# A change to a kernel

A Trainium2 kernel in raw Bass. Each change is traced through the code before it is run; then its result is given, and at the end why.

## The inputs

From the reference program:

~~~python
D_MODEL = 1024
BATCH = 1
SEQ = 256
DEPTH = 2
GRID_W = 64
CTX_LEN = 256
N_MIXERS = 2
N_HEADS = 16
HEAD_DIM = D_MODEL // N_HEADS
NA_KH = 8
NA_KW = 16
NA_QCB = NA_KW
NA_KCB = 2 * NA_KW
WA_KV_HEADS = 4
WA_GROUPS = N_HEADS // WA_KV_HEADS
WA_WINDOW = 128
WA_BLOCK = 128
D_FF = 2816
FFN_RES = 0.5
ROPE_BASE = 10000.0
N_MOD = 9
ALPHA = (2 * DEPTH) ** 0.25
BETA = (8 * DEPTH) ** -0.25
LN_EPS = 1e-5
NEG_INF = -1e30
N_NA_LAYERS = (DEPTH + 1) // 2
N_WA_LAYERS = DEPTH // 2
EPS = 1e-6
FFN_DIM = 1408
Q_BLOCK = 128
SB_HEADS = 4
SB_HEAD_DIM = 64
SB_WIDTH = SB_HEADS * SB_HEAD_DIM
ML_HEADS = 4
ML_HEAD_DIM = 128
ML_WIDTH = ML_HEADS * ML_HEAD_DIM
ML_CHUNK = 128
ML_CONV = 4
ML_FORGET_BIAS_LO = 3.0
ML_FORGET_BIAS_HI = 6.0
MLA_HEADS = 4
MLA_NOPE = 64
MLA_ROPE = 32
MLA_QK = MLA_NOPE + MLA_ROPE
MLA_V = 64
MLA_WIDTH = MLA_HEADS * MLA_V
MLA_Q_RANK = 256
MLA_KV_RANK = 128
ROPE_THETA = 10000.0
N_BRANCH = 3
N_IN = sum(w for _, w in SEGMENTS)
_drawn_inputs = setup_inputs
def setup_inputs(seed=0):
    out = dict(first_inputs(seed))
    for name, value in second_inputs(seed + 1).items():
        if name != "x":
            out[name + "_2"] = value
    return out
def setup_inputs(seed=0):
    import zlib
    import numpy as np
    out = dict(_drawn_inputs(seed))
    spreads = {}
    factors = {'b_mod': 4.81,
     'na_rpb': 8.0,
     'wa_sinks': 8.0,
     'ffn1_norm_2': 4.368,
     'mix_norm_2': 3.165,
     'ml_conv_b_2': 50.69,
     'ml_out_norm_2': 7.252,
     'mla_q_norm_2': 8.0,
     'mla_kv_norm_2': 8.0,
     'mla_q_gain_2': 8.0,
     'mla_k_gain_2': 8.0,
     'ffn2_norm_2': 5.486}
    for name, (base, spread) in spreads.items():
        noise = np.random.default_rng([zlib.crc32(name.encode()), seed]).standard_normal(out[name].shape)
        drawn = base * np.exp(spread * noise) if base else spread * noise
        out[name] = __import__('jax').numpy.asarray(drawn.astype(out[name].dtype))
    for name, factor in factors.items():
        out[name] = (out[name] * factor).astype(out[name].dtype)
    return out
~~~

## The kernel

This version passes the check below. Parts that the changes do not touch are left out, as marked.

~~~python
from contextlib import ExitStack
import numpy as np
import concourse.bass as bass
from concourse import mybir
P = 128
D = 1024
KC = D // P
S = 256
T2 = 2 * S
FF = 2816
HALF = FF // 2
FC = HALF // P
FF2 = 1408
NH = 16
HD = 64
GRID_W = 64
# ... lines 17 to 22 left out
START_CHUNKS = 2 * KC
# ... lines 24 to 26 left out
QK = 96
# ... lines 28 to 38 left out
    def up(self, label=None):
        self.n += 1
        if label is not None:
            self.book[(self.name, label)] = self.n
        return self.sem, 1
    def here(self):
        return self.sem, self.n
    def at(self, *label):
        label = label[0] if len(label) == 1 else label
        if (self.name, label) not in self.book:
            self.book.setdefault("missing", set()).add((self.name, label))
        return self.sem, self.book.get((self.name, label), 1)
def columns(*widths):
    at, out = 0, {}
# ... lines 53 to 58 left out
CONSTW, N_CONSTW = columns(("rope_cos", S), ("rope_sin", S))
# ... lines 60 to 63 left out
VEC2, N_VEC2 = columns(("ffn1_norm", KC), ("mix_norm", KC), ("ffn2_norm", KC), ("b_sbq", 2), ("b_sbk", 2),
                       ("b_mlqk", 8), ("b_mlo", 4), ("b_cq", 2), ("b_ckv", 1), ("b_kr", 1), ("b_gates", 24),
                       ("conv_w", 32), ("conv_b", 8), ("ml_gain", 4), ("q_norm", 2), ("kv_norm", 1),
                       ("q_gain", 1), ("k_gain", 1))
# ... lines 68 to 73 left out
        at, n = cols[name]
# ... lines 75 to 128 left out
    phases = {}
    def ffn(name, arrays, at, halves):
        for half in range(halves):
# ... lines 132 to 152 left out
    for ph in phases.values():
        ph.u0 = u
        u += ph.n
    return phases
def build(nc, A, book):
    phases = plan()
# ... lines 159 to 161 left out
    def sb(name, shape, dt=F32, scope=ctx):
        return scope.enter_context(nc.sbuf_tensor(name, shape, dt))
# ... lines 164 to 167 left out
    banks = ctx.enter_context(nc.psum_tensor("banks", [P, 8, 512], F32))
    raw = [sb(f"raw{i}", [P, FC * 256]) for i in range(2)]
    whi = [sb(f"whi{i}", [P, FC * 256], F32R) for i in range(2)]
    wlo = [sb(f"wlo{i}", [P, FC * 256], F32R) for i in range(2)]
    h = sb("h", [P, KC, T2])
    squares = sb("squares", [P, 2, T2])
    sums = sb("sums", [P, 2, T2])
    scaled = sb("scaled", [P, 2, T2])
    full_u = sb("full_u", [P, 2, T2])
    rstd = sb("rstd", [P, T2])
    var = sums[:, 0]
    k1 = sb("k1", [P, N_CONST1])
    small = sb("small", [P, 160])
    v2 = sb("v2", [P, 2, N_VEC2])
    vX1 = sb("vX1", [P, KC])
    vX0 = sb("vX0", [P, KC])
# ... lines 184 to 190 left out
    vS1 = sb("vS1", [P, 7, KC, 2], scope=block1)
    vS0 = sb("vS0", [P, 7, KC, 2], scope=block1)
# ... lines 193 to 195 left out
    uhi = sb("uhi", [P, KC, T2], F32R, scope=block1)
    ulo = sb("ulo", [P, KC, T2], F32R, scope=block1)
# ... lines 198 to 200 left out
    fhi = sb("fhi", [P, FC, T2], F32R, scope=ffn1_mem)
    flo = sb("flo", [P, FC, T2], F32R, scope=ffn1_mem)
# ... lines 203 to 255 left out
    def c(name):
        table, cols = next((t, n) for t, n in ((k1, CONST1), (window_tables, CONSTW), (k2, CONST2)) if name in n)
        at, n = cols[name]
        return table[:, at:at + n]
    def vec2(l, name, k=0, n=1):
        at = VEC2[name][0] + k
# ... lines 262 to 266 left out
    product = sem("product_done")
    evicted = sem("product_evicted")
# ... lines 269 to 284 left out
    f_silu, f_hi, f_split = sem("ffn_silu_done"), sem("ffn_hidden_hi_done"), sem("ffn_hidden_split_done")
    PE_, ACT_, DVE_, POOL_ = tally("pe_step"), tally("act_step"), tally("dve_step"), tally("pool_step")
    f_scaled, f_full = sem("ffn_gate_scaled"), sem("ffn_hidden_done")
    vec2_loaded = sem("block2_vectors_loaded")
# ... lines 289 to 299 left out
    def split_hi(act, u, it=None, early=False):
        if u >= n_units or (it is None and u in split_early and not early):
            return
        act.wait_ge(landed[u % 2], plus(16 * (u // 2 + 1), 16, it))
        if u >= 2:
            act.wait_ge(product, plus(2 * (u - 1), 4, it))
        act.copy(whi[u % 2][:, 0:unit_size[u]], raw[u % 2][:, 0:unit_size[u]]).then_inc(hi_done, 1)
    def split_lo(dve, u, it=None, early=False):
        if u >= n_units or (it is None and u in split_early and not early):
            return
        n = unit_size[u]
        dve.wait_ge(hi_done, plus(u + 1, 2, it))
        dve.tensor_tensor(wlo[u % 2][:, 0:n], raw[u % 2][:, 0:n], whi[u % 2][:, 0:n].bitcast(F32),
                          ALU.subtract).then_inc(lo_done, 1)
# ... lines 314 to 316 left out
    def split_hi_piece(act, u, piece):
        a = split_piece(u, piece)
        if piece == 0:
            act.wait_ge(landed[u % 2], 16 * (u // 2 + 1))
            act.wait_ge(product, 2 * (u - 1))
        ins = act.copy(whi[u % 2][:, a], raw[u % 2][:, a])
        if piece:
            ins.then_inc(hi_done, 1)
        else:
            ins.then_inc(*ACT_.up(("first half hi", u)))
    def split_lo_piece(dve, u, piece):
        a = split_piece(u, piece)
        if piece:
            dve.wait_ge(hi_done, u + 1)
        else:
            dve.wait_ge(*ACT_.at("first half hi", u))
        ins = dve.tensor_tensor(wlo[u % 2][:, a], raw[u % 2][:, a], whi[u % 2][:, a].bitcast(F32), ALU.subtract)
        if piece:
            ins.then_inc(lo_done, 1)
        else:
            ins.then_inc(*DVE_.up(("first half lo", u)))
    def split_lo_half(dve, u, piece):
        a = split_piece(u, piece)
        dve.wait_ge(hi_done, u + 1)
        ins = dve.tensor_tensor(wlo[u % 2][:, a], raw[u % 2][:, a], whi[u % 2][:, a].bitcast(F32), ALU.subtract)
        if piece:
# ... lines 343 to 350 stand in the diff
        if pairs:
            with e.Fori(0, pairs) as it:
                for j in range(2):
                    one(ph.u0 + first + j, 2 * it + (first + j), it)
        for i in range(first + 2 * pairs, ph.n):
            one(ph.u0 + i, i, None)
    def start_unit(pe, u, it=None, per=2):
        pe.wait_ge(lo_done, plus(u + 1, per, it))
        if u >= 2:
            pe.wait_ge(evicted, plus(u - 1, per, it))
    def bank(u, half):
        return 2 * (u % 2) + half
    def cols(t, u, k, a, b):
        return t[u % 2][:, k * 256 + a:k * 256 + b]
    def feature_major(pe, u, half, chunks, x_hi, x_lo, T, out=None, arrived=None):
        out = banks[:, bank(u, half), 0:T] if out is None else out
        for n, k in enumerate(chunks):
            if arrived is not None:
                pe.wait_ge(*arrived(k))
            w_hi, w_lo = cols(whi, u, k, half * P, half * P + P), cols(wlo, u, k, half * P, half * P + P)
# ... lines 371 to 374 left out
    def chunk_product(pe, u, half, k, x_hi, x_lo, T):
        out = banks[:, bank(u, half), 0:T]
        w_hi, w_lo = cols(whi, u, k, half * P, half * P + P), cols(wlo, u, k, half * P, half * P + P)
# ... lines 378 to 381 left out
    def part_product(pe, u, half, k, x_hi, x_lo, part, start, stop):
        a, b = PARTS[part]
        out = banks[:, bank(u, half), a:b]
        w_hi, w_lo = cols(whi, u, k, half * P, half * P + P), cols(wlo, u, k, half * P, half * P + P)
# ... lines 386 to 398 left out
        for cc in range(4, KC):
# ... lines 400 to 405 left out
        for bank_, summed, last, ready, name in (
                (4 + 2 * part, sums[:, 0, a:b], h[:, KC - 1, a:b], h_ready(s, KC - 1, part), "mean"),
                (5 + 2 * part, sums[:, 1, a:b], squares[:, (KC - 1) % 2, a:b], ACT_.at("sq", s, KC - 1, part), "means")):
# ... lines 409 to 426 left out
    def first_two_units_pe(pe, ph, s):
        u0, u1 = ph.u0, ph.u0 + 1
        first_latents_pe(pe, u0, s)
        start_unit(pe, u1)
        for half in range(2):
            part_unit(pe, u1, half, KC, uhi, ulo, 0)
        for k in range(KC):
            pe.wait_ge(*DVE_.at("u", s, k, 1))
            for half in range(2):
                mm = part_product(pe, u0, half, k, uhi, ulo, 1, k == 0, k == KC - 1)
                if k == KC - 1:
# ... lines 438 to 445 stand in the diff
            for v in (u,):
                for half in range(2):
                    out = banks[:, bank(v, half), 0:T]
                    w_hi, w_lo = (cols(t, v, k, half * P, half * P + P) for t in (whi, wlo))
                    pe.matmul(out, w_hi, x_hi[:, k, 0:T], start=(k == 0), stop=False)
                    pe.matmul(out, w_hi, x_lo[:, k, 0:T], start=False, stop=False)
                    mm = pe.matmul(out, w_lo, x_hi[:, k, 0:T], start=False, stop=(k == KC - 1))
                    if k == KC - 1:
                        mm.then_inc(product, 1)
            if s == 7 and k >= SQUARES_BEHIND:
                square_mean_pe(pe, k - SQUARES_BEHIND)
        if s == 7:
            for k in range(KC - SQUARES_BEHIND, KC):
                square_mean_pe(pe, k)
# ... lines 460 to 470 left out
    MOD_FIRST = {"L0.ffn0.in0": 16, "L0.ffn0.out0": 32, "L0.ffn0.in1": 44, "L0.q": 60, "L0.k": 64, "L0.ffn1.in0": 72,
# ... lines 472 to 474 left out
    def mod_load(pool, n, it=None):
# ... lines 476 to 478 left out
    def mod_loads(pool, name):
        first = MOD_FIRST[name]
        count = 2 * KC if ".in" in name else KC // 2 if name == "L0.q" else 4 * MODS_PER_UNIT[name]
        if first == START_CHUNKS:
            for n in range(first, first + 2):
                mod_load(pool, n)
            first, count = first + 2, count - 2
# ... lines 486 to 488 left out
    def mod_products(dve, n, it=None, source=None, ready=None):
        source_of_start = source is not None
        source = mod_slot[:, n % 2] if source is None else source
        ready = (mod_landed[n % 2], plus(16 * ((n - START_CHUNKS) // 2 + 1), 32, it)) if ready is None else ready
# ... lines 493 to 503 left out
        def chunk(n):
            i = n % START_SLOTS
            if n >= START_SLOTS:
                sp.wait_ge(*PE_.at("scale column", n - START_SLOTS))
            sp.dma_start(scale_start[:, i], A["w_mod_scale"][n]).then_inc(scale_landed[i], 16)
            if n >= START_SLOTS:
                sp.wait_ge(mod_done, 2 * (n - START_SLOTS + 1))
            sp.dma_start(shift_start[:, i], A["w_mod"][n]).then_inc(shift_landed[i], 16)
# ... lines 512 to 543 left out
        def chunk(u, k):
            for half in range(2):
                out = banks[:, bank(u, half), :]
                w_hi, w_lo = (cols(t, u, k, half * P, half * P + P) for t in (whi, wlo))
                pe.matmul(out, w_hi, uhi[:, k, :], start=(k == 0), stop=False)
                pe.matmul(out, w_hi, ulo[:, k, :], start=False, stop=False)
                mm = pe.matmul(out, w_lo, uhi[:, k, :], start=False, stop=(k == KC - 1))
                if k == KC - 1:
                    mm.then_inc(product, 1)
# ... lines 553 to 567 left out
        at = VEC1["b_mod"][0] + n
# ... lines 569 to 602 left out
        first, last = chunks[0] * KC, (chunks[-1] + 1) * KC
        mv = mods[:].rearrange("p l m v -> p (l m) v")[:, first:last]
        at = VEC1["b_mod"][0]
        bias = v1[:, at + first:at + last].rearrange("p (m o) -> p m o", o=1)
# ... lines 607 to 647 left out
        for cc in range(KC):
# ... lines 649 to 656 left out
        for cc in ccs:
# ... lines 658 to 661 left out
    def sums_pool(pool, s, T, source, mean):
        for cc in range(KC - 1):
            if mean:
                pool.wait_ge(*source(cc))
                if cc == 0:
                    pool.tensor_copy(sums[:, 0, 0:T], h[:, 0, 0:T]).then_inc(*POOL_.up(("sum", s, cc)))
                else:
                    pool.wait_ge(*POOL_.at("sum", s, cc - 1))
                    pool.tensor_tensor(sums[:, 0, 0:T], sums[:, 0, 0:T], h[:, cc, 0:T], ALU.add)\
                        .then_inc(*POOL_.up(("sum", s, cc)))
            pool.wait_ge(*ACT_.at("sq", s, cc))
            if cc == 0:
                pool.tensor_copy(sums[:, 1, 0:T], squares[:, 0, 0:T]).then_inc(*POOL_.up(("sq sum", s, cc)))
            else:
# ... lines 676 to 717 stand in the diff
            if ready is not None:
                act.wait_ge(*ready(cc))
            x = h[:, cc] if src is None else src(cc)
            chunk_input_act(act, s, T, cc, scale, shift, x_hi, x)
    def chunk_input_act(act, s, T, cc, scale, shift, x_hi, x):
        for kind, a, b in kinds(T):
            args = dict(scale=scale(cc, kind)) | ({} if shift is None else dict(bias=shift(cc, kind)))
            act.activation(x_hi[:, cc, a:b], x[:, a:b], ACT.Identity, **args)\
                .then_inc(*ACT_.up(("u hi", s, cc)))
        if shift is None:
            return
        if cc >= 2:
            act.wait_ge(*DVE_.at("u", s, cc - 2))
        act.activation(full_u[:, cc % 2, 0:S], x[:, 0:S], ACT.Identity, scale=scale(cc, 0),
                       bias=shift(cc, 0)).then_inc(*ACT_.up(("full", s, cc)))
    def full_ctx_pool(pool, s):
        for cc in range(KC):
# ... lines 735 to 743 left out
    def low_dve(dve, s, T, cc, x_hi, x_lo):
        dve.wait_ge(*ACT_.at("full", s, cc))
        if T == T2:
            dve.wait_ge(*POOL_.at("full", s, cc))
        dve.tensor_tensor(x_lo[:, cc, 0:T], full_u[:, cc % 2, 0:T], x_hi[:, cc, 0:T].bitcast(F32),
                          ALU.subtract).then_inc(*DVE_.up(("u", s, cc)))
# ... lines 750 to 760 left out
        for cc in range(KC):
# ... lines 762 to 768 left out
    def last_evicted(ph):
        return lambda cc: (DVE_.at("half of last unit", ph.u0) if cc == KC - 2 else (evicted, ph.u0 + cc // 2 + 1))
# ... lines 771 to 779 left out
        u, half = out_of(s).u0 + cc // 2, cc % 2
# ... lines 781 to 785 left out
        ins = dve.scalar_tensor_tensor(h[:, cc, a:b], banks[:, bank(u, half), a:b], gated_by(cc, part),
                                       h[:, cc, a:b], ALU.mult, ALU.add)
# ... lines 788 to 797 left out
        dve.tensor_scalar(var[:, a:b], var[:, a:b], 0.0, None, ALU.max).then_inc(*DVE_.up(("var", s, part)))
# ... lines 799 to 815 left out
        u0 = out_of(s).u0
        split_lo(dve, u0 + 3)
        for cc in range(4, KC):
# ... lines 819 to 821 left out
        for cc in range(4):
# ... lines 823 to 827 left out
        for cc in range(2):
# ... lines 829 to 853 left out
        for cc in range(5, KC):
# ... lines 855 to 872 left out
        for cc in ccs:
# ... lines 874 to 927 left out
        u0 = out_of(s).u0
# ... lines 929 to 936 left out
        for cc in (4, 5, 6):
# ... lines 938 to 942 left out
        for cc in range(2):
# ... lines 944 to 948 left out
        for cc in range(3, KC):
# ... lines 950 to 961 left out
        for cc in ccs:
# ... lines 963 to 965 left out
        before = None if cc <= 4 else part
        pool.wait_ge(*h_ready(s, cc, part))
        if cc == 0:
            pool.tensor_copy(sums[:, 0, a:b], h[:, 0, a:b]).then_inc(*POOL_.up(("sum", s, cc, part)))
# ... lines 970 to 987 left out
    def norm_in_parts_pool(pool, s):
        for cc in range(4):
            part_sums_pool(pool, s, cc, None)
        for cc in (4, 5, 6):
            part_sums_pool(pool, s, cc, 0)
        part_sums_pool(pool, s, 4, 1)
        for cc in range(KC):
# ... lines 995 to 999 left out
        for cc in range(KC):
            part_full_pool(pool, s, cc, 1)
        T = T2 if s < 4 else S
        for cc in range(KC):
            for part in range(T // S):
                pool.wait_ge(*ACT_.at("u hi", s, cc, part))
                pool.wait_ge(*POOL_.at("full", s, cc, part))
            pool.tensor_scalar(h[:, cc, 0:T], h[:, cc, 0:T], gA[:, s - 1, cc:cc + 1],
                               bA[:, s - 1, cc:cc + 1], ALU.mult, ALU.add).then_inc(*POOL_.up(("h", s, cc)))
    def scale1(s):
        return lambda cc, kind: vS1[:, s, cc, kind:kind + 1]
# ... lines 1011 to 1038 stand in the diff
        act.activation(u2hi[:, cc, 0:S], h[:, cc, 0:S], ACT.Identity, scale=vec2(l, name, cc))\
            .then_inc(*ACT_.up(("u hi", s, cc)))
    def folded_lo_dve(dve, s, cc):
        l, name = FOLDED[s]
        dve.wait_ge(*ACT_.at("u hi", s, cc))
        dve.scalar_tensor_tensor(u2lo[:, cc, 0:S], h[:, cc, 0:S], vec2(l, name, cc),
                                 u2hi[:, cc, 0:S].bitcast(F32), ALU.mult, ALU.subtract)\
            .then_inc(*DVE_.up(("u", s, cc)))
# ... lines 1047 to 1055 left out
    def first_z_units_pe(pe, l, s):
        u0 = phases[f"M{l}.z"].u0
        for u, x_hi, x_lo, ready in ((u0, yhi, ylo, "first"), (u0 + 1, u2hi, u2lo, "u")):
            start_unit(pe, u)
            for k in range(KC):
                pe.wait_ge(*DVE_.at(ready, s, k))
                for half in range(2):
                    mm = chunk_product(pe, u, half, k, x_hi, x_lo, S)
# ... lines 1064 to 1070 stand in the diff
            dve.wait_ge(product, 2 * u0 + half + 1)
# ... lines 1072 to 1113 stand in the diff
            if cc == 5:
                first_z_dve(dve, l)
            if cc < KC:
                if cc >= 4:
# ... lines 1118 to 1125 left out
        for cc in range(KC):
# ... lines 1127 to 1131 left out
    seen, at = {}, 0
    for name, ph in phases.items():
# ... lines 1134 to 1138 left out
    folded_seen, at = {}, 0
    for name in ("M0.ffn0.in0", "M0.ffn1.in0", "M1.ffn0.in0", "M1.ffn1.in0"):
        folded_seen[name] = at
        at += phases[name].n
    def folded_in_act(act, name, s, buf):
# ... lines 1144 to 1166 stand in the diff
            dve.tensor_tensor(buf["a"][:, u % 2, 0:S], banks[:, bank(u, 0), 0:S], rstd[:, 0:S], ALU.mult)                .then_inc(f_scaled, 1)
            dve.wait_ge(product, plus(2 * u + 2, 4, it))
            dve.tensor_tensor(buf["full"][:, u % 2, 0:S], banks[:, bank(u, 1), 0:S], rstd[:, 0:S], ALU.mult)                .then_inc(evicted, 1)
            if u == ph.u0 and s != 7:
                split_lo(dve, u + 2)
            dve.wait_ge(evicted, plus(u + 1, 2, it))
            dve.wait_ge(f_silu, plus(f + 1, 2, it))
            dve.tensor_tensor(buf["full"][:, u % 2, 0:S], buf["a"][:, u % 2, 0:S], buf["full"][:, u % 2, 0:S],
                              ALU.mult).then_inc(f_full, 1)
            if it is not None or ph.u0 < u < ph.u0 + ph.n - 1:
                split_lo(dve, u + 2, it)
# ... lines 1178 to 1204 stand in the diff
            if u >= 2:
                act.wait_ge(evicted, plus(u - 1, 2, it))
            act.activation(buf["a"][:, u % 2, 0:T], banks[:, bank(u, 0), 0:T], ACT.Silu).then_inc(f_silu, 1)
            if T == S and (it is not None or u + 1 < ph.u0 + ph.n):
# ... lines 1209 to 1219 stand in the diff
            dve.wait_ge(f_silu, plus(f + 1, 2, it))
            if f >= 2:
                dve.wait_ge(f_split, plus(f - 1, 2, it))
            dve.tensor_tensor(buf["full"][:, u % 2, 0:T], buf["a"][:, u % 2, 0:T], banks[:, bank(u, 1), 0:T],
# ... lines 1224 to 1226 left out
            dve.wait_ge(f_hi, plus(f + 1, 2, it))
            dve.tensor_tensor(buf["lo"][:, i, 0:T], buf["full"][:, u % 2, 0:T],
                              buf["hi"][:, i, 0:T].bitcast(F32), ALU.subtract).then_inc(f_split, 1)
# ... lines 1230 to 1236 stand in the diff
        for i in range(ph.n if s is None else 2):
            start_unit(pe, ph.u0 + i)
            for half in range(2):
# ... lines 1240 to 1244 left out
    def out_pe(pe, name, T, x_hi, x_lo, arrived, s=None):
        ph = phases[name]
# ... lines 1247 to 1259 left out
    def out_act(act, name, s=None, T=None):
        ph = phases[name]
        if name not in ("M0.wo", "M1.wo"):
            split_hi(act, ph.u0 + 1)
        for i in range(ph.n):
# ... lines 1265 to 1268 left out
            if s in FOLDED or s in FIRST_FOLDED:
# ... lines 1270 to 1277 left out
                if i == ph.n - 1 and s in FIRST_FOLDED:
                    split_hi_piece(act, TAKES[s].u0 + 1, 0)
                    split_hi_piece(act, TAKES[s].u0 + 1, 1)
                elif i == ph.n - 1:
# ... lines 1282 to 1296 stand in the diff
            u = ph.u0 + i
            if i or name not in ("M0.wo", "M1.wo"):
                split_lo(dve, u + 1)
# ... lines 1300 to 1305 stand in the diff
                if ready is not None:
                    dve.wait_ge(*ready(cc))
                for kind, a, b in kinds(T):
                    ins = dve.scalar_tensor_tensor(h[:, cc, a:b], banks[:, bank(u, half), a:b], gated_by(cc, kind),
# ... lines 1310 to 1333 left out
    def gate1(s):
        return lambda cc, kind: vG[:, s, cc, kind:kind + 1]
    def block1_ffn(engine, e, tag, s, T):
        after = dict(s=s + 1, T=T)
        if engine == "pe":
# ... lines 1339 to 1346 stand in the diff
                if half and T == T2:
                    norm_in_parts_act(e, s + 1)
                else:
                    out_act(e, f"{tag}.out{half}", **(after if half else {}))
        if engine == "dve":
            for half in range(2):
# ... lines 1353 to 1359 stand in the diff
                    mod_loads(e, f"{tag}.{part}")
            if T == T2:
                if s == 3:
# ... lines 1363 to 1396 left out
                    p0, a = tile["at"]
# ... lines 1398 to 1486 left out
                dve.tensor_tensor(y_lo[:, t["chunk"], 0:w], banks[:, 6 + t["group"] % 2, 0:w],
                                  y_hi[:, t["chunk"], 0:w].bitcast(F32), ALU.subtract)\
# ... lines 1489 to 1504 left out
                    tiles[-1]["added ready"] = POOL_.at("bias", hd, t) if t < 2 else None
# ... lines 1506 to 1525 left out
        for what, T in (("q", Tq), ("k", T2)):
# ... lines 1527 to 1545 left out
        ph = phases[f"{tag}.v"]
# ... lines 1547 to 1574 left out
        for what, T, dst, scale in (("q", Tq, qT, -HD ** -0.5), ("k", T2, kT, 1.0)):
# ... lines 1576 to 1591 left out
        ph = phases[f"{tag}.v"]
# ... lines 1593 to 1628 left out
        ph = phases[f"{tag}.v"]
# ... lines 1630 to 1669 left out
                    pool.tensor_tensor(bias, mask, bias, ALU.subtract).then_inc(*POOL_.up(("bias", 2 * ck + side, t)))
# ... lines 1671 to 1682 left out
    LF, CUM, FTOT, R_, M_, RMAX, NEGM, EXPARG, EXPS, DEN, RDEN, SS, MNEW, ABS = 0, 1, 2, 3, 4, 5, 6, 7, 9, 11, 13, 14, 15, 16
# ... lines 1684 to 1741 left out
        act.activation(e, e, ACT.Exp, scale=-1.0).then_inc(*ACT_.up())
        act.wait_ge(*ACT_.here())
        act.activation(e, e, ACT.Ln, bias=c("one")).then_inc(*ACT_.up(("sb ln", l, r)))
# ... lines 1745 to 1847 left out
        act.activation(ab, ab, ACT.Exp, scale=-1.0).then_inc(*ACT_.up())
        act.wait_ge(*ACT_.here())
        act.activation(ab, ab, ACT.Ln, bias=c("one")).then_inc(*ACT_.up(("ml ln", l)))
# ... lines 1851 to 2598 left out
    def _(pe):
# ... lines 2600 to 2605 left out
        block1_ffn("pe", pe, "L0.ffn1", 2, T2)
        block1_ffn("pe", pe, "L1.ffn0", 3, T2)
        qkv_pe(pe, "L1", 4, S)
# ... lines 2609 to 2615 stand in the diff
            ffn_in_pe(pe, f"M{l}.ffn0.in0", s, S, u2hi, u2lo)
            ffn_out_pe(pe, f"M{l}.ffn0.out0", S, NARROW)
            mix_pe(pe, l, s + 1)
# ... lines 2619 to 2653 left out
    def _(dve):
        start_dve(dve)
        block1_ffn("dve", dve, "L0.ffn0", 0, T2)
        qkv_dve(dve, "L0")
        attention_dve(dve, "L0", na_steps(), uhi, ulo)
        out_dve(dve, "L0.wo", T2, gate1(1), lambda cc: POOL_.at("h", 1, cc), 2)
        block1_ffn("dve", dve, "L0.ffn1", 2, T2)
# ... lines 2661 to 2667 stand in the diff
        for l in range(2):
            s = 7 + 3 * l
            half_gate = lambda cc, kind: 0.5
            folded_in_dve(dve, f"M{l}.ffn0.in0", s, NARROW)
# ... lines 2672 to 2795 left out
~~~

## The check

Each version is built for the chip and then run in the instruction-level simulator with its race detector on. The run must end, and the outputs must be finite and agree with the reference within bounds. A version can fail by a data race, a semaphore race, a deadlock, NaN or inf, wrong values, a read of memory that it has not written, or a refusal by the build. The simulator fills memory that was never written with NaN and refuses most reads of bytes that still belong to an earlier tile.

## Change 1, to the kernel above

~~~diff
--- before.py
+++ after.py
@@ -343,8 +343,8 @@
             ins.then_inc(lo_done, 1)
         else:
             ins.then_inc(*DVE_.up(("first half lo", u)))
-    def sweep(e, ph, one, tail=0):
-        first = min(2, ph.n)
+    def sweep(e, ph, one, tail=0, first=2):
+        first = min(first, ph.n)
         for i in range(first):
             one(ph.u0 + i, i, None)
         pairs = (ph.n - first - 1 - tail) // 2 if ph.n >= 8 else 0
@@ -438,8 +438,27 @@
                     mm.then_inc(product, 1)
         for half in range(2):
             part_unit(pe, u1, half, KC, uhi, ulo, 1).then_inc(product, 1)
-    def first_unit(pe, ph, s, x_hi, x_lo, T):
-        u = ph.u0
+    PLAIN_UNITS = 3
+    def plain_units_pe(pe, ph, s):
+        x_hi, x_lo = plain_tiles(s)
+        for u in range(ph.u0, ph.u0 + PLAIN_UNITS):
+            start_unit(pe, u)
+            for k in range(KC):
+                if u == ph.u0:
+                    pe.wait_ge(*DVE_.at("plain", s, k))
+                for half in range(2):
+                    out = banks[:, bank(u, half), 0:S + 2]
+                    w_hi, w_lo = (cols(t, u, k, half * P, half * P + P) for t in (whi, wlo))
+                    pe.matmul(out, w_hi, x_hi[:, k, 0:S + 2], start=(k == 0), stop=False)
+                    pe.matmul(out, w_hi, x_lo[:, k, 0:S + 2], start=False, stop=False)
+                    mm = pe.matmul(out, w_lo, x_hi[:, k, 0:S + 2], start=False, stop=(k == KC - 1))
+                    if k == KC - 1:
+                        mm.then_inc(product, 1)
+                if u == ph.u0 and k == (2 if s == 5 else 1):
+                    mean_pe(pe, s, S, last_evicted(BEFORE_CENTRED[s]))
+                if u == ph.u0 and k == (4 if s == 5 else 3):
+                    means_pe(pe, s, S)
+    def first_unit(pe, ph, s, x_hi, x_lo, T, u):
         start_unit(pe, u)
         for k in range(KC):
             pe.wait_ge(*DVE_.at("u", s, k))
@@ -676,42 +695,134 @@
                 pool.wait_ge(*POOL_.at("sq sum", s, cc - 1))
                 pool.tensor_tensor(sums[:, 1, 0:T], sums[:, 1, 0:T], squares[:, cc % 2, 0:T], ALU.add)\
                     .then_inc(*POOL_.up(("sq sum", s, cc)))
-    def means_pe(pe, s, T, source):
-        def mean_of(bank_, summed, x, ready):
-            pe.matmul(banks[:, bank_, 0:T], c("mean1024"), summed, start=True, stop=False)
-            pe.wait_ge(*ready)
-            return pe.matmul(banks[:, bank_, 0:T], c("mean1024"), x, start=False, stop=True)
-        if source is not None:
-            pe.wait_ge(*POOL_.at("sum", s, KC - 2))
-            mean_of(4, sums[:, 0, 0:T], h[:, KC - 1, 0:T], source(KC - 1)).then_inc(*PE_.up(("mean", s)))
+    def mean_of(pe, bank_, summed, x, ready, T):
+        pe.matmul(banks[:, bank_, 0:T], c("mean1024"), summed, start=True, stop=False)
+        pe.wait_ge(*ready)
+        return pe.matmul(banks[:, bank_, 0:T], c("mean1024"), x, start=False, stop=True)
+    def mean_pe(pe, s, T, source):
+        pe.wait_ge(*POOL_.at("sum", s, KC - 2))
+        mean_of(pe, 4, sums[:, 0, 0:T], h[:, KC - 1, 0:T], source(KC - 1), T).then_inc(*PE_.up(("mean", s)))
+    def means_pe(pe, s, T):
         pe.wait_ge(*POOL_.at("sq sum", s, KC - 2))
-        mean_of(5, sums[:, 1, 0:T], squares[:, (KC - 1) % 2, 0:T], ACT_.at("sq", s, KC - 1))\
+        mean_of(pe, 5, sums[:, 1, 0:T], squares[:, (KC - 1) % 2, 0:T], ACT_.at("sq", s, KC - 1), T)\
             .then_inc(*PE_.up(("means", s)))
     TAKES = {s: ph for s, ph in zip([x for x in range(6)] + list(range(7, 13)), after_norm)}
     CENTRED = {5: TAKES[5], 6: TAKES[7]}
+    BEFORE_CENTRED = {5: phases["L1.wo"], 6: phases["L1.ffn1.out1"]}
+    PLAIN_OF = {"L1.ffn1.in0": 5, "M0.ffn0.in0": 6}
+    def rstd_of(s, T):
+        return rstd[:, S:T2] if s == 6 else rstd[:, 0:T]
+    def plain_tiles(s):
+        return (fhi[:, FC - KC:FC], flo[:, FC - KC:FC]) if s == 5 else (uhi, ulo)
+    def plain_vectors(s):
+        return (vS1[:, s, :, 0], vS0[:, s, :, 0]) if s == 5 else (vX1[:], vX0[:])
+    def plain_result(s, j, half):
+        u = CENTRED[s].u0 + j
+        at = slice((j // 2) * S, (j // 2 + 1) * S)
+        if s == 6:
+            return (scaled, full_u)[half][:, j % 2, at]
+        if half == 0:
+            return scaled[:, u % 2, at]
+        return full_u[:, u % 2, S:T2] if j < 2 else squares[:, 0, 0:S]
+    plain_mean = sums[:, 1, S:T2]
+    def plain_shift(j):
+        return small[:, 4 * j + 2:4 * j + 4]
+    def plain_columns_dve(dve, s):
+        x_hi, x_lo = plain_tiles(s)
+        if s == 6:
+            l, name = FOLDED[s + 1]
+            at = VEC2[name][0]
+            gain = v2[:, l, at:at + KC]
+            dve.wait_ge(vec2_loaded, 16)
+            dve.tensor_tensor(vX1[:], vS1[:, s, :, 0], gain, ALU.mult).then_inc(*DVE_.up())
+            dve.tensor_tensor(vX0[:], vS0[:, s, :, 0], gain, ALU.mult).then_inc(*DVE_.up())
+            dve.wait_ge(*DVE_.here())
+        for i, vector in enumerate(plain_vectors(s)):
+            dve.tensor_copy(x_hi[:, :, S + i], vector).then_inc(*DVE_.up())
+        dve.wait_ge(*DVE_.here())
+        for i, vector in enumerate(plain_vectors(s)):
+            dve.tensor_tensor(x_lo[:, :, S + i], vector, x_hi[:, :, S + i].bitcast(F32), ALU.subtract)\
+                .then_inc(*DVE_.up(("plain columns", s)))
+    def plain_hi_act(act, s, cc):
+        act.wait_ge(*DVE_.at("plain columns", s))
+        act.wait_ge(*last_evicted(BEFORE_CENTRED[s])(cc))
+        act.activation(plain_tiles(s)[0][:, cc, 0:S], h[:, cc, 0:S], ACT.Identity,
+                       scale=plain_vectors(s)[0][:, cc:cc + 1]).then_inc(*ACT_.up(("plain hi", s, cc)))
+    def plain_lo_dve(dve, s, cc):
+        x_hi, x_lo = plain_tiles(s)
+        dve.wait_ge(*ACT_.at("plain hi", s, cc))
+        dve.scalar_tensor_tensor(x_lo[:, cc, 0:S], h[:, cc, 0:S], plain_vectors(s)[0][:, cc:cc + 1],
+                                 x_hi[:, cc, 0:S].bitcast(F32), ALU.mult, ALU.subtract)\
+            .then_inc(*DVE_.up(("plain", s, cc)))
+    def plain_evict_dve(dve, s, j):
+        u = CENTRED[s].u0 + j
+        b = bank(u, 0)
+        gain, shift = small[:, 4 * j:4 * j + 2], plain_shift(j)
+        dve.wait_ge(product, 2 * u + 2)
+        dve.tensor_scalar(gain, banks[:, b:b + 2, S], -1.0, None, ALU.mult).then_inc(*DVE_.up())
+        dve.tensor_copy(shift, banks[:, b:b + 2, S + 1]).then_inc(*DVE_.up())
+        dve.wait_ge(*DVE_.here())
+        for half in range(2):
+            ins = dve.scalar_tensor_tensor(plain_result(s, j, half), plain_mean, gain[:, half:half + 1],
+                                           banks[:, b + half, 0:S], ALU.mult, ALU.add)
+            if half:
+                ins.then_inc(evicted, 1)
+            else:
+                ins.then_inc(*DVE_.up())
+        dve.wait_ge(*DVE_.here())
+        dve.wait_ge(evicted, u + 1)
+        for half in range(2):
+            x = plain_result(s, j, half)
+            dve.tensor_tensor(x, x, rstd_of(s, S), ALU.mult).then_inc(*DVE_.up(("plain out", s, j)))
     def rstd_act(act, s, T, mean):
         if mean:
             act.wait_ge(*PE_.at("mean", s))
             act.activation(var[:, 0:T], banks[:, 4, 0:T], ACT.Square).then_inc(*ACT_.up(("mean2", s)))
-            split_hi_piece(act, CENTRED[s].u0 + 1, 1)
+            act.copy(plain_mean, banks[:, 4, 0:T]).then_inc(*ACT_.up(("mean copy", s)))
             act.wait_ge(*DVE_.at("var", s))
             act.activation(var[:, 0:T], var[:, 0:T], ACT.Ln, bias=c("ln_eps")).then_inc(*ACT_.up())
         else:
             act.wait_ge(*PE_.at("means", s))
             act.activation(var[:, 0:T], banks[:, 5, 0:T], ACT.Ln, bias=c("rms_eps")).then_inc(*ACT_.up())
         act.wait_ge(*ACT_.here())
-        act.activation(rstd[:, 0:T], var[:, 0:T], ACT.Exp, scale=-0.5).then_inc(*ACT_.up(("rstd", s)))
+        act.activation(rstd_of(s, T), var[:, 0:T], ACT.Exp, scale=-0.5).then_inc(*ACT_.up(("rstd", s)))
     CENTRED_EARLY = 4
     def centre_dve(dve, s, T):
-        dve.wait_ge(*ACT_.at("mean2", s))
+        u = CENTRED[s].u0 + 1
+        plain_lo_dve(dve, s, KC - 2)
+        split_lo_piece(dve, u, 0)
+        plain_lo_dve(dve, s, KC - 1)
+        split_lo_piece(dve, u, 1)
+        dve.wait_ge(*ACT_.at("mean copy", s))
+        for cc in range(CENTRED_EARLY):
+            centre_chunk(dve, s, T, cc)
         dve.wait_ge(*PE_.at("means", s))
         dve.tensor_tensor(var[:, 0:T], banks[:, 5, 0:T], var[:, 0:T], ALU.subtract).then_inc(*DVE_.up())
         dve.wait_ge(*DVE_.here())
         dve.tensor_scalar(var[:, 0:T], var[:, 0:T], 0.0, None, ALU.max).then_inc(*DVE_.up(("var", s)))
-        for cc in range(CENTRED_EARLY):
+        for cc in range(CENTRED_EARLY, KC):
             centre_chunk(dve, s, T, cc)
+        dve.wait_ge(*ACT_.at("rstd", s))
+    def scale_chunk(dve, s, T, cc):
+        dve.wait_ge(*DVE_.at("centred", s, cc))
+        dve.tensor_tensor(h[:, cc, 0:T], h[:, cc, 0:T], rstd_of(s, T), ALU.mult).then_inc(*DVE_.up(("n", s, cc)))
+    def normed_chunks_dve(dve, s, T, chunk):
+        u0 = CENTRED[s].u0
+        scale_chunk(dve, s, T, 0)
+        scale_chunk(dve, s, T, 1)
+        plain_evict_dve(dve, s, 0)
+        split_lo(dve, u0 + 2)
+        for cc in range(KC):
+            if cc == 2:
+                plain_evict_dve(dve, s, 1)
+                split_lo(dve, u0 + 3)
+            chunk(cc)
+            if cc + 2 < KC:
+                scale_chunk(dve, s, T, cc + 2)
+        plain_evict_dve(dve, s, 2)
+        split_lo(dve, u0 + 4)
     def centre_chunk(dve, s, T, cc):
-        dve.tensor_tensor(h[:, cc, 0:T], h[:, cc, 0:T], banks[:, 4, 0:T], ALU.subtract)\
+        dve.tensor_tensor(h[:, cc, 0:T], h[:, cc, 0:T], plain_mean, ALU.subtract)\
             .then_inc(*DVE_.up(("centred", s, cc)))
     def layer_input_act(act, s, T, ready, scale, shift, x_hi, src=None):
         for cc in range(KC):
@@ -1011,28 +1122,18 @@
     def shift1(s):
         return lambda cc, kind: vS0[:, s, cc, kind:kind + 1]
     def norm1_dve(dve, s, T):
-        split_lo_piece(dve, CENTRED[s].u0 + 1, 0)
         centre_dve(dve, s, T)
-        dve.wait_ge(*ACT_.at("rstd", s))
-        for cc in range(KC + 1):
-            if cc < KC:
-                dve.wait_ge(*DVE_.at("centred", s, cc))
-                dve.tensor_tensor(h[:, cc, 0:T], h[:, cc, 0:T], rstd[:, 0:T], ALU.mult)\
-                    .then_inc(*DVE_.up(("n", s, cc)))
-            if cc < KC - CENTRED_EARLY:
-                centre_chunk(dve, s, T, cc + CENTRED_EARLY)
-            if cc and s < 6:
-                low_dve(dve, s, T, cc - 1, uhi, ulo)
-        split_lo_piece(dve, CENTRED[s].u0 + 1, 1)
+        normed_chunks_dve(dve, s, T, lambda cc: low_dve(dve, s, T, cc, uhi, ulo))
     def norm1_act(act, s, T):
+        u0 = CENTRED[s].u0
         rstd_act(act, s, T, True)
-        if s < 6:
-            layer_input_act(act, s, T, lambda cc: DVE_.at("n", s, cc), scale1(s), shift1(s), uhi)
-            return
+        split_hi(act, u0 + 2)
         for cc in range(KC):
             act.wait_ge(*DVE_.at("n", s, cc))
-            act.activation(h[:, cc, 0:T], h[:, cc, 0:T], ACT.Identity, scale=vS1[:, s, cc, 0:1],
-                           bias=vS0[:, s, cc, 0:1]).then_inc(*ACT_.up(("h", s, cc)))
+            chunk_input_act(act, s, T, cc, scale1(s), shift1(s), uhi, h[:, cc])
+            if cc == 1:
+                split_hi(act, u0 + 3)
+        split_hi(act, u0 + 4)
     FOLDED = {7: (0, "ffn1_norm"), 9: (0, "ffn2_norm"), 10: (1, "ffn1_norm"), 12: (1, "ffn2_norm")}
     def folded_hi_act(act, s, cc):
         l, name = FOLDED[s]
@@ -1064,7 +1165,7 @@
                     if k == KC - 1:
                         mm.then_inc(product, 1)
                 if ready == "first" and k == 3:
-                    means_pe(pe, s, S, None)
+                    means_pe(pe, s, S)
     def first_z_dve(dve, l):
         u0 = phases[f"M{l}.z"].u0
         for half in range(2):
@@ -1072,42 +1173,29 @@
             dve.tensor_tensor(sbq[:, half], banks[:, bank(u0, half), 0:S], rstd[:, 0:S], ALU.mult)\
                 .then_inc(*DVE_.up(("sbq scaled", l, half)))
     def last_norm1_dve(dve, s):
-        l, name = FOLDED[s + 1]
-        at = VEC2[name][0]
-        gain = v2[:, l, at:at + KC]
-        dve.wait_ge(vec2_loaded, 16)
-        dve.tensor_tensor(vX1[:], vS1[:, s, :, 0], gain, ALU.mult).then_inc(*DVE_.up())
-        dve.tensor_tensor(vX0[:], vS0[:, s, :, 0], gain, ALU.mult).then_inc(*DVE_.up(("vX", s)))
-        split_lo_piece(dve, CENTRED[s].u0 + 1, 0)
+        def chunk(k):
+            dve.wait_ge(*ACT_.at("u hi", s + 1, k))
+            dve.tensor_scalar(h[:, k, 0:S], h[:, k, 0:S], vS1[:, s, k, 0:1], vS0[:, s, k, 0:1],
+                              ALU.mult, ALU.add).then_inc(*DVE_.up(("h", s, k)))
+            dve.wait_ge(*DVE_.at("h", s, k))
+            folded_lo_dve(dve, s + 1, k)
         centre_dve(dve, s, S)
-        dve.wait_ge(*ACT_.at("rstd", s))
-        for cc in range(KC + 1):
-            if cc < KC:
-                dve.wait_ge(*DVE_.at("centred", s, cc))
-                dve.tensor_tensor(h[:, cc, 0:S], h[:, cc, 0:S], rstd[:, 0:S], ALU.mult)\
-                    .then_inc(*DVE_.up(("n", s, cc)))
-            if cc < KC - CENTRED_EARLY:
-                centre_chunk(dve, s, S, cc + CENTRED_EARLY)
-            if cc:
-                k = cc - 1
-                dve.wait_ge(*ACT_.at("u hi", s + 1, k))
-                dve.tensor_scalar(h[:, k, 0:S], h[:, k, 0:S], vS1[:, s, k, 0:1], vS0[:, s, k, 0:1],
-                                  ALU.mult, ALU.add).then_inc(*DVE_.up(("h", s, k)))
-                dve.wait_ge(*DVE_.at("h", s, k))
-                folded_lo_dve(dve, s + 1, k)
-        split_lo_piece(dve, CENTRED[s].u0 + 1, 1)
+        normed_chunks_dve(dve, s, S, chunk)
     SQUARES_BEHIND = 2
     def last_norm1_act(act, s):
+        u0 = CENTRED[s].u0
         rstd_act(act, s, S, True)
-        act.wait_ge(*DVE_.at("vX", s))
+        split_hi(act, u0 + 2)
         for cc in range(KC):
             act.wait_ge(*DVE_.at("n", s, cc))
             act.activation(u2hi[:, cc, 0:S], h[:, cc, 0:S], ACT.Identity, scale=vX1[:, cc:cc + 1],
                            bias=vX0[:, cc:cc + 1]).then_inc(*ACT_.up(("u hi", s + 1, cc)))
+            if cc == 1:
+                split_hi(act, u0 + 3)
             if cc >= SQUARES_BEHIND:
                 squares_act(act, s + 1, S, lambda k: DVE_.at("h", s, k), (cc - SQUARES_BEHIND,))
+        split_hi(act, u0 + 4)
         squares_act(act, s + 1, S, lambda k: DVE_.at("h", s, k), range(KC - SQUARES_BEHIND, KC))
-        split_hi(act, TAKES[s + 1].u0 + 2)
     def norm2_dve(dve, s, l, name, x_hi, x_lo):
         dve.wait_ge(*ACT_.at("rstd", s))
         for cc in range(KC + 1):
@@ -1144,23 +1232,40 @@
         ph = phases[name]
         def one(u, i, it):
             f, g = seen[name] + u - ph.u0, folded_seen[name] + u - ph.u0
+            plain = s == 7 and it is None and u < ph.u0 + PLAIN_UNITS
             if u == ph.u0 and s != 7:
                 split_hi(act, u + 2)
             act.wait_ge(f_scaled, plus(g + 1, 2, it))
             act.activation(buf["a"][:, u % 2, 0:S], buf["a"][:, u % 2, 0:S], ACT.Silu).then_inc(f_silu, 1)
-            if it is not None or ph.u0 < u < ph.u0 + ph.n - 1:
+            if not plain and (it is not None or ph.u0 < u < ph.u0 + ph.n - 1):
                 split_hi(act, u + 2, it)
             act.wait_ge(f_full, plus(g + 1, 2, it))
             act.copy(buf["hi"][:, i, 0:S], buf["full"][:, u % 2, 0:S]).then_inc(f_hi, 1)
-        sweep(act, ph, one, 2)
+        sweep(act, ph, one, 2, PLAIN_UNITS if s == 7 else 2)
     def folded_in_dve(dve, name, s, buf):
         ph = phases[name]
         def one(u, i, it):
             f, g = seen[name] + u - ph.u0, folded_seen[name] + u - ph.u0
+            plain = s == 7 and it is None and u < ph.u0 + PLAIN_UNITS
             if u == ph.u0:
-                if s == 7:
-                    split_lo(dve, u + 2)
                 dve.wait_ge(*ACT_.at("rstd", s))
+            if plain:
+                j = u - ph.u0
+                if f >= 2:
+                    dve.wait_ge(f_split, f - 1)
+                dve.wait_ge(*DVE_.at("plain out", s - 1, j))
+                dve.scalar_tensor_tensor(buf["a"][:, u % 2, 0:S], plain_result(s - 1, j, 0), plain_shift(j)[:, 0:1],
+                                         rstd[:, 0:S], ALU.add, ALU.mult).then_inc(f_scaled, 1)
+                dve.scalar_tensor_tensor(buf["full"][:, u % 2, 0:S], plain_result(s - 1, j, 1), plain_shift(j)[:, 1:2],
+                                         rstd[:, 0:S], ALU.add, ALU.mult).then_inc(*DVE_.up(("plain up", s - 1, j)))
+                dve.wait_ge(*DVE_.at("plain up", s - 1, j))
+                dve.wait_ge(f_silu, f + 1)
+                dve.tensor_tensor(buf["full"][:, u % 2, 0:S], buf["a"][:, u % 2, 0:S], buf["full"][:, u % 2, 0:S],
+                                  ALU.mult).then_inc(f_full, 1)
+                dve.wait_ge(f_hi, f + 1)
+                dve.tensor_tensor(buf["lo"][:, i, 0:S], buf["full"][:, u % 2, 0:S],
+                                  buf["hi"][:, i, 0:S].bitcast(F32), ALU.subtract).then_inc(f_split, 1)
+                return
             dve.wait_ge(product, plus(2 * u + 1, 4, it))
             if f >= 2:
                 dve.wait_ge(f_split, plus(f - 1, 2, it))
@@ -1178,27 +1283,42 @@
             dve.wait_ge(f_hi, plus(f + 1, 2, it))
             dve.tensor_tensor(buf["lo"][:, i, 0:S], buf["full"][:, u % 2, 0:S],
                               buf["hi"][:, i, 0:S].bitcast(F32), ALU.subtract).then_inc(f_split, 1)
-        sweep(dve, ph, one, 2)
+        sweep(dve, ph, one, 2, PLAIN_UNITS if s == 7 else 2)
     def ffn_in_pe(pe, name, s, T, x_hi, x_lo):
         ph = phases[name]
+        plain = PLAIN_OF.get(name)
         def one(u, i, it):
             if T == T2 and ph in after_norm and u <= ph.u0 + 1:
                 if u == ph.u0 and s:
                     first_two_units_pe(pe, ph, s)
                 return
+            if plain is not None and it is None and u <= ph.u0 + PLAIN_UNITS:
+                if u == ph.u0:
+                    plain_units_pe(pe, ph, plain)
+                if u == ph.u0 + PLAIN_UNITS:
+                    first_unit(pe, ph, s, x_hi, x_lo, T, u)
+                return
             if ph in after_norm and u == ph.u0:
-                first_unit(pe, ph, s, x_hi, x_lo, T)
-                if s in FOLDED and s != 7:
-                    means_pe(pe, s, S, None)
+                first_unit(pe, ph, s, x_hi, x_lo, T, u)
+                means_pe(pe, s, S)
                 return
             start_unit(pe, u, it)
             for half in range(2):
                 feature_major(pe, u, half, range(KC), x_hi, x_lo, T).then_inc(product, 1)
-        sweep(pe, ph, one)
+        sweep(pe, ph, one, 0, 2 if plain is None else PLAIN_UNITS + 1)
     def ffn_in_act(act, name, T, buf):
         ph = phases[name]
+        plain = PLAIN_OF.get(name)
         def one(u, i, it):
             f = seen[name] + u - ph.u0
+            if plain is not None and it is None and u < ph.u0 + PLAIN_UNITS:
+                j = u - ph.u0
+                act.wait_ge(*DVE_.at("plain out", plain, j))
+                act.activation(buf["a"][:, u % 2, 0:T], plain_result(plain, j, 0), ACT.Silu,
+                               bias=plain_shift(j)[:, 0:1]).then_inc(f_silu, 1)
+                act.wait_ge(*DVE_.at("plain full", plain, j))
+                act.copy(buf["hi"][:, i, 0:T], buf["full"][:, u % 2, 0:T]).then_inc(f_hi, 1)
+                return
             if T == T2 or u == ph.u0:
                 split_hi(act, u + 1, it)
             act.wait_ge(product, plus(2 * u + 1, 4, it))
@@ -1209,11 +1329,24 @@
                 split_hi(act, u + 2, it)
             act.wait_ge(evicted, plus(u + 1, 2, it))
             act.copy(buf["hi"][:, i, 0:T], buf["full"][:, u % 2, 0:T]).then_inc(f_hi, 1)
-        sweep(act, ph, one, 2 if T == S else 0)
+        sweep(act, ph, one, 2 if T == S else 0, 2 if plain is None else PLAIN_UNITS)
     def ffn_in_dve(dve, name, T, buf):
         ph = phases[name]
+        plain = PLAIN_OF.get(name)
         def one(u, i, it):
             f = seen[name] + u - ph.u0
+            if plain is not None and it is None and u < ph.u0 + PLAIN_UNITS:
+                j = u - ph.u0
+                if f >= 2:
+                    dve.wait_ge(f_split, f - 1)
+                dve.wait_ge(f_silu, f + 1)
+                dve.scalar_tensor_tensor(buf["full"][:, u % 2, 0:T], plain_result(plain, j, 1), plain_shift(j)[:, 1:2],
+                                         buf["a"][:, u % 2, 0:T], ALU.add, ALU.mult)\
+                    .then_inc(*DVE_.up(("plain full", plain, j)))
+                dve.wait_ge(f_hi, f + 1)
+                dve.tensor_tensor(buf["lo"][:, i, 0:T], buf["full"][:, u % 2, 0:T],
+                                  buf["hi"][:, i, 0:T].bitcast(F32), ALU.subtract).then_inc(f_split, 1)
+                return
             if (T == T2 or u == ph.u0) and (u > ph.u0 or name != "L0.ffn0.in1"):
                 split_lo(dve, u + 1, it)
             dve.wait_ge(product, plus(2 * u + 2, 4, it))
@@ -1230,7 +1363,7 @@
             if it is not None and name in MOD_FIRST:
                 for n in range(2):
                     mod_products(dve, MOD_FIRST[name] + 2 * ((u - ph.u0) % 2) + n, it)
-        sweep(dve, ph, one, 2 if T == S else 0)
+        sweep(dve, ph, one, 2 if T == S else 0, 2 if plain is None else PLAIN_UNITS)
         vectors_after(dve, name)
     def ffn_out_pe(pe, name, T, buf, s=None):
         ph, before = phases[name], seen[name.replace("out", "in")]
@@ -1282,15 +1415,17 @@
                     split_hi(act, TAKES[s].u0 + 1, early=True)
                 continue
             if i < ph.n - 1:
+                for cc in (2 * i, 2 * i + 1):
+                    plain_hi_act(act, s, cc)
                 squares_act(act, s, T, last_evicted(ph), (2 * i, 2 * i + 1))
                 continue
             act.preload_act_table_set("natural_log_exp_and_others")
+            plain_hi_act(act, s, KC - 2)
             squares_act(act, s, T, last_evicted(ph), (KC - 2,))
-            if s in CENTRED:
-                split_hi_piece(act, CENTRED[s].u0 + 1, 0)
-            else:
-                split_hi(act, TAKES[s].u0 + 1, early=True)
+            split_hi_piece(act, CENTRED[s].u0 + 1, 0)
+            plain_hi_act(act, s, KC - 1)
             squares_act(act, s, T, last_evicted(ph), (KC - 1,))
+            split_hi_piece(act, CENTRED[s].u0 + 1, 1)
     def out_dve(dve, name, T, gated_by, ready, s=None):
         ph = phases[name]
         for i in range(2 if s in (1, 2, 3, 4) else ph.n):
@@ -1300,6 +1435,11 @@
             if (s in FOLDED or s in FIRST_FOLDED) and i:
                 for cc in (2 * i - 2, 2 * i - 1):
                     folded_lo_dve(dve, s, cc) if s in FOLDED else first_lo_dve(dve, s, cc)
+            if s in CENTRED and i == 1:
+                plain_columns_dve(dve, s)
+            if s in CENTRED and i:
+                for cc in (2 * i - 2, 2 * i - 1):
+                    plain_lo_dve(dve, s, cc)
             for half in range(2):
                 cc = 2 * i + half
                 dve.wait_ge(product, 2 * u + half + 1)
@@ -1339,8 +1479,6 @@
             for half in range(2):
                 ffn_in_pe(e, f"{tag}.in{half}", s, T, uhi, ulo)
                 ffn_out_pe(e, f"{tag}.out{half}", T, WIDE, s + 1 if half and T == T2 else None)
-            if T == S:
-                means_pe(e, s + 1, T, last_evicted(phases[f"{tag}.out1"]))
         if engine == "act":
             for half in range(2):
                 ffn_in_act(e, f"{tag}.in{half}", T, WIDE)
@@ -1353,7 +1491,7 @@
                 ffn_in_dve(e, f"{tag}.in{half}", T, WIDE)
                 out_dve(e, f"{tag}.out{half}", T, gate1(s),
                         last_evicted(phases[f"{tag}.out0"]) if half else lambda cc: POOL_.at("h", s, cc),
-                        s + 1 if half and T == T2 else None)
+                        s + 1 if half else None)
         if engine == "pool":
             for part in ("in0", "out0", "in1"):
                 if f"{tag}.{part}" in MOD_FIRST:
@@ -2609,7 +2747,6 @@
         qkv_done(pe, "L1")
         attention_pe(pe, "L1", wa_steps())
         out_pe(pe, "L1.wo", S, uhi, ulo, lambda k: DVE_.at("L1", "out", k))
-        means_pe(pe, 5, S, last_evicted(phases["L1.wo"]))
         block1_ffn("pe", pe, "L1.ffn1", 5, S)
         for l in range(2):
             s = 7 + 3 * l
@@ -2661,7 +2798,7 @@
         block1_ffn("dve", dve, "L1.ffn0", 3, T2)
         qkv_dve(dve, "L1")
         attention_dve(dve, "L1", wa_steps(), uhi, ulo)
-        out_dve(dve, "L1.wo", S, gate1(4), lambda cc: POOL_.at("h", 4, cc))
+        out_dve(dve, "L1.wo", S, gate1(4), lambda cc: POOL_.at("h", 4, cc), 5)
         norm1_dve(dve, 5, S)
         block1_ffn("dve", dve, "L1.ffn1", 5, S)
         last_norm1_dve(dve, 6)
~~~

### Trace

1. Hunks in order.
- `sweep` gains `first`.
- New `plain_units_pe`: three units of width `S + 2` into banks 0-3, and the means into banks 4 and 5.
- `means_pe` is split in two. New plain helpers use `fhi/flo[:, 3:11]` or `uhi/ulo`, `scaled`, `full_u`, `squares`, `small[:, 0:12]`, `plain_mean = sums[:, 1, S:T2]` and `rstd_of`.
- `norm1_*` and `last_norm1_*` are rebuilt. The `vX` label and its ACT wait are removed.
- The folded and ffn in-phases get plain branches.
- `out_act` and `out_dve` call the plain helpers, and two `means_pe` calls go.

2. Operands. N = 258 fp32 fits one bank, and 258 ≤ T2 = 512. FC = 1408/128 = 11, so `fhi[:, 3:11]` has 8 chunks. `banks[:, b:b + 2, S]` steps one bank along the partition. `scalar_tensor_tensor` has one PSUM tensor input. The width-1 strided copies into F32R `x_hi` have a 4-byte dtype. No new memory is allocated.

3. Unit numbers. `PLAIN_OF` gives s=5 for `L1.ffn1.in0` and s=6 for `M0.ffn0.in0`. An in-phase appears to have FC = 11 units. The parity of u0 is in left-out lines.

4. `product` and `evicted`. Each plain unit adds 2 to `product`, and `plain_evict_dve` adds 1 to `evicted` on half 1. The plain branches of `ffn_in_dve` and `folded_in_dve` add none. `start_unit(u0+2)` needs `evicted >= u0+1`, given by evict 0. `first_unit(u0+3)` needs u0+2, given by evict 1. The bank reads of `gain` and `shift` complete at `DVE_.here()`, and half 0 precedes half 1 on the DVE queue. The counts stay level.

5. Splits, s=5.
- u0+1 goes in pieces in `out_act` and `centre_dve`; u0+2..u0+4 go in `norm1_act` and `normed_chunks_dve`.
- ACT starts at `first=3` with the tail `split_hi(act, u + 2, it)`: u0+3 gives u0+5, which continues the sequence.
- With n=11, first=3 and tail=2, pairs = 5//2 = 2, covering i=3..6; i=7..10 are static.
- PE has first=4 and pairs = 6//2 = 3, covering i=4..9, then 10. The loop never reaches a plain branch, since `it is None` fails there.
- `plus` offsets: on trip 0 the unit is `ph.u0 + first + j`, and it advances 2 per trip, whatever `first` is.

6. Is there a cycle around `rstd`?
- PE in unit u0 at k=2 waits on `POOL sum` and `evicted` of `L1.wo`; at k=4 it waits on `sq` 7.
- ACT order: plain_hi 6, sq 6, piece 0, plain_hi 7, sq 7, piece 1, then `rstd_act`. Piece 0 waits `product >= 2*u0`, met by the out phase.
- DVE order: plain_lo 6, lo piece 0, plain_lo 7, lo piece 1, then `mean copy`. None of these needs PE beyond k=2.
- `split_hi(u0+2)` waits `product >= 2(u0+1)`, which needs plain 0..7 and the other waits of unit u0.
- `split_hi(u0+3)` at cc=1 needs unit u0+1, whose `lo_done` came in `centre_dve`.
- DVE `split_lo(u0+3)` at cc=2 needs ACT past cc=1, which needs `n` 1, given early.
- ACT at cc=2 waits `u` 0, given at chunk(0), and `n` 2.
- `split_hi(u0+4)` needs unit u0+2, free after evict 0 and `split_lo(u0+2)`.
No cycle forms.

7. `plain_mean` and banks 4/5. The `T = S` pool sums use only `0:S`, so `sums[:, 1, S:T2]` is free. DVE waits `mean copy`, which follows `mean2` on `ACT_`, so `var` is ordered too. Only ACT now reads bank 4, and DVE reads bank 5 after `means`.

8. Centring overwrites `h`. Are all readers of raw `h` done? `mean copy` follows ACT's plain_hi and squares on the same tally. The PE read of `h[:, 7]` precedes `mean`. The pool sums precede `mean` through `sum` 6. DVE's own plain_lo 7 read has no explicit wait before `centre_chunk` 7 writes; intervening `DVE_.here()` at the `var` step covers it. Chunks 0..3 are centred before that wait. Their plain_lo reads were waited on only by PE (`plain` 0..2 before `mean` at k=2; 0..1 for s=6). Chunk 3 (and 2 for s=6) rests on same-engine order or on `evicted` waits; `mean_pe` waits `evicted >= out.u0+4` from DVE instructions issued later, which closes it by queue order.

9. Staging of `plain_result`, s=5. Up halves for j<2 go to `full_u[:, ., S:T2]`, while ACT writes `full_u[:, ., 0:S]`; these are disjoint. j=2 goes to `squares[:, 0, 0:S]`, whose pool and PE readers precede `means`. Gates go to `scaled[:, u % 2]`, with j=2 at `S:T2`. Does `buf["a"]` or `buf["full"]` alias these? The WIDE definition is left out. If `a` is `scaled` and `full` is `full_u`, the Silu is in place for j<2, and j=2 lies outside `0:S`, which fits the chosen layout. The s=6 overlap with NARROW cannot be formed from printed lines.

10. `fhi[:, 3:11]` reuse. ACT writes `buf["hi"][:, 3]` at unit u0+3 after `evicted >= u0+4`, so the plain matmuls are done. i=0..2 lie outside the slice. For s=6, `uhi` was last read by `L1.ffn1.in1`, complete before the out1 evictions that `plain_hi_act` waits on; the columns are written at i=1, after eviction 0.

11. `vX1`, `vX0`. `plain_hi_act` waits `plain columns`, later on `DVE_` than both writes, so the removed `vX` wait is covered. ACT at i=0 waiting on DVE i=1: DVE first runs `split_lo(u+1)`, needing a `split_hi` whose position is partly left out; `split_hi` ahead of the squares in the loop is not printed.

12. `rstd` for s=6 goes to `S:T2`, so the s=7 write to `0:S` does not hit evict 2's read. The s=7 `rstd` needs square means issued in `first_unit(u0+3)`, which needs evict 1 and `split_lo(u0+3)`, both before `folded_in_dve`. ACT's squares after `split_hi(u0+4)` wait on `sq mean` 4 and 5, which PE issues inside the same `first_unit(u0+3)`. The s=7 `Ln` writes `var`, last read by ACT itself.

13. Folded s=7 splits. Plain units skip them; u0+3 issues u0+5 on both engines. `f_scaled`, `f_silu`, `f_full`, `f_hi` and `f_split` each gain 1 per unit, as before.

14. Values. With x = h·g, columns W·g and W·shift, evict forms (W(hg) − mean·Wg)·rstd, and the shift is added as bias. For s=6 the RMS `rstd` multiplies the sum. The algebra matches.

15. `small[:, 0:12]` holds gain and shift. Other users are left out; attention before s=5 has finished by then. ACT reads `shift` after `plain out`.

16. In `ffn_in_act` j=2, the Silu rewrites `a[:, u0 % 2]`, read by DVE at j=0; ACT waited `plain full` 0. That DVE write to `full[..., 0:T]` follows its own `low_dve` reads with `DVE_.here()` in evict 2 between them.

17. Weighing. No printed line gives a certain fault. The riskiest new access is the reuse of `h` and `full_u` around centring, closed by `dve.wait_ge(*ACT_.at("mean copy", s))` and the `DVE_.here()` in `plain_evict_dve`. The residual risk is a race in unseen aliasing. The forecast is a pass.

Verdict before the run: it passes the check (chance of passing: 62 in 100).

### Result

The version passed the check. It also gave the right result on a Trainium2 chip.

## Why change 1 passed

A near version failed with a data race:

~~~text
PsumBankConflict: PSUM bank conflict (core 0): Activation READ(banks) and the earlier DVE READ(banks) both use PSUM bank 4, partitions 0-31, and nothing orders them: the earlier instruction is DVE instruction #1334 and engine Activation is only synchronized with DVE instructions through #1327.
Prior Instruction I-21637 : DVE TensorTensor out=[dt.float32@h_set+1536:[[4096, 128], [1, 256]]] in=[dt.float32@h_set+1536:[[4096, 128], [1, 256]], dt.float32@banks_set+2048:[[4096, 128], [1, 256]]] op=AluOpType.subtract  update:S[dve_step]++1
[cut]
~~~

From that version to this one:

~~~diff
--- before.py
+++ after.py
@@ -763,5 +763,4 @@
         dve.tensor_copy(shift, banks[:, b:b + 2, S + 1]).then_inc(*DVE_.up())
         dve.wait_ge(*DVE_.here())
-        dve.wait_ge(*ACT_.at("mean copy", s))
         for half in range(2):
             ins = dve.scalar_tensor_tensor(plain_result(s, j, half), plain_mean, gain[:, half:half + 1],
@@ -794,9 +793,8 @@
         split_lo_piece(dve, u, 0)
         plain_lo_dve(dve, s, KC - 1)
-        dve.wait_ge(*PE_.at("mean", s))
+        split_lo_piece(dve, u, 1)
+        dve.wait_ge(*ACT_.at("mean copy", s))
         for cc in range(CENTRED_EARLY):
             centre_chunk(dve, s, T, cc)
-        split_lo_piece(dve, u, 1)
-        dve.wait_ge(*ACT_.at("mean2", s))
         dve.wait_ge(*PE_.at("means", s))
         dve.tensor_tensor(var[:, 0:T], banks[:, 5, 0:T], var[:, 0:T], ALU.subtract).then_inc(*DVE_.up())
@@ -825,5 +823,5 @@
         split_lo(dve, u0 + 4)
     def centre_chunk(dve, s, T, cc):
-        dve.tensor_tensor(h[:, cc, 0:T], h[:, cc, 0:T], banks[:, 4, 0:T], ALU.subtract)\
+        dve.tensor_tensor(h[:, cc, 0:T], h[:, cc, 0:T], plain_mean, ALU.subtract)\
             .then_inc(*DVE_.up(("centred", s, cc)))
     def layer_input_act(act, s, T, ready, scale, shift, x_hi, src=None):
~~~

The weakest place is PSUM bank 4, which holds the mean. The change gives ACT a second read of it, `act.copy(plain_mean, banks[:, 4, 0:T])`, after the Square.

The Trainium skill's PSUM page gives the rule: two engines on one bank and quadrant at once collide, read against read included, with an error and wrong data for the readers. The message applies the same rule.

In the near version, `centre_chunk` read `banks[:, 4, 0:T]` after only `PE_.at("mean", s)`. ACT waits on that same label, so both engines were released onto bank 4 together, and the `mean2` wait came after the four early chunks. I-21637 is chunk 3: `h_set+1536` is 3 × 512 and `banks_set+2048` is 4 × 512. The ACT instruction is not named; it is likely the Square or the copy in `rstd_act`.

In this version `centre_chunk` subtracts `plain_mean` from SBUF, behind `dve.wait_ge(*ACT_.at("mean copy", s))`. ACT is then the only reader of bank 4 in this norm. That wait also orders the SBUF copy and, through the `ACT_` count, the Square into `var`.

The original kernel also read bank 4 from DVE. There the `mean2` wait stood before every `centre_chunk`, and the Square was ACT's only read.

The trace in hindsight. Step 7 decided it: DVE waits on `mean copy`, and "Only ACT now reads bank 4". It did not state the read-against-read collision rule that makes this matter.

Two details are false, and neither changes the verdict. Step 8 says that only PE waited on the early `plain_lo` reads, but `plain_hi_act` for chunk 6 waits on `DVE_.at("half of last unit", ph.u0)`, a later count of the same tally, before `mean copy`. Step 9 gives `squares[:, 0, 0:S]` a PE reader, but `means_pe` reads slot `(KC - 1) % 2`, which is 1.

Step 3's 11 units was a guess, and step 5's pairs (2 and 3) rest on it. Steps 9, 11 and 15 rested on left-out lines: WIDE and NARROW aliasing, the place of `split_hi` in `out_act`, and other users of `small`. Steps 4 and 8 leaned on DVE queue order. The pass under the race detector settles these doubts for the simulator, and the chip run gave the right result.

To carry over. When a change adds or moves a ScalarE or VectorE read of a PSUM bank, list every engine that reads that bank and find the waits that order one reader after the other. A shared wait on the producing matmul releases both at once, and two reads of one bank and quadrant collide.
